# A change to a kernel

A Trainium2 kernel in Tile. Each change is traced through the code before it is run; then its result is given, and at the end why.

## The inputs

From the reference program:

~~~python
D_MODEL = 1024
BATCH = 1
SEQ = 256
DEPTH = 2
N_A_LAYERS = DEPTH // 2
N_B_LAYERS = DEPTH - N_A_LAYERS
DN_ALPHA = (2.0 * DEPTH) ** 0.25
DN_BETA = (8.0 * DEPTH) ** -0.25
LN_EPS = 1e-5
HEAD_NORM_EPS = 1e-6
MIX_WIDTH = D_MODEL
MEM_LEN = 256
MEM_HEADS = 4
MEM_HEAD_DIM = D_MODEL // 16
MEM_WIDTH = MEM_HEADS * MEM_HEAD_DIM
GLA_HEADS = 4
GLA_DV = (MIX_WIDTH - MEM_WIDTH) // GLA_HEADS
GLA_DK = GLA_DV // 2
GLA_GATE_RANK = 16
GLA_TAU = 16.0
GLA_CHUNK = 64
GLA_QK_WIDTH = GLA_HEADS * GLA_DK
GLA_V_WIDTH = GLA_HEADS * GLA_DV
DIL_PAIRS = ((128, 1), (512, 4), (2048, 16))
DIL_GROUPS = len(DIL_PAIRS)
DIL_SLOTS = 6
DIL_HEAD_DIM = (MIX_WIDTH - MEM_WIDTH) // DIL_SLOTS
DIL_BLOCK = 128
DIL_Q_WIDTH = DIL_GROUPS * DIL_SLOTS * DIL_HEAD_DIM
DIL_KV_WIDTH = DIL_SLOTS * DIL_HEAD_DIM
PEER_N_KEYS = 128
PEER_EXPERTS = PEER_N_KEYS * PEER_N_KEYS
PEER_HEADS = 8
PEER_TOPK = 16
PEER_QDIM = 256
PEER_HALF = PEER_QDIM // 2
PEER_TOKEN_BLOCK = 128
A_IN_WIDTH = A_M1
def setup_inputs(seed: int = 0) -> dict:
    key = jax.random.key(seed)
    ks = jax.random.split(key, 20)
    n = jax.random.normal
    D = D_MODEL
    return {
        'x': n(ks[0], (BATCH, SEQ, D), jnp.float32),
        'mem': n(ks[1], (BATCH, MEM_LEN, D), jnp.float32),
        'a_w_in': n(ks[2], (N_A_LAYERS, D, A_IN_WIDTH), jnp.float32) * D ** -0.5,
        'a_w_gate2': n(ks[3], (N_A_LAYERS, GLA_GATE_RANK, GLA_QK_WIDTH), jnp.float32) * GLA_GATE_RANK ** -0.5,
        'a_b_gate': 0.02 * n(ks[4], (N_A_LAYERS, GLA_QK_WIDTH), jnp.float32),
        'a_norm_g': 1.0 + 0.02 * n(ks[5], (N_A_LAYERS, GLA_V_WIDTH), jnp.float32),
        'b_w_in': n(ks[6], (N_B_LAYERS, D, B_IN_WIDTH), jnp.float32) * D ** -0.5,
        'shared_w_kv': n(ks[7], (D, 2 * DIL_KV_WIDTH), jnp.float32) * D ** -0.5,
        'w_mem_kv': n(ks[8], (DEPTH, D, 2 * MEM_WIDTH), jnp.float32) * D ** -0.5,
        'w_out': n(ks[9], (DEPTH, MIX_WIDTH, D), jnp.float32) * (MIX_WIDTH ** -0.5 * DN_BETA),
        'ln_mix_g': 1.0 + 0.02 * n(ks[10], (DEPTH, D), jnp.float32),
        'ln_mix_b': 0.02 * n(ks[11], (DEPTH, D), jnp.float32),
        'ln_ffn_g': 1.0 + 0.02 * n(ks[12], (DEPTH, D), jnp.float32),
        'ln_ffn_b': 0.02 * n(ks[13], (DEPTH, D), jnp.float32),
        'peer_w_q': n(ks[14], (DEPTH, D, PEER_HEADS * PEER_QDIM), jnp.float32) * D ** -0.5,
        'peer_sub_keys': n(ks[15], (DEPTH, 2, PEER_N_KEYS, PEER_HALF), jnp.float32) * PEER_HALF ** -0.5,
        'peer_u': n(ks[16], (DEPTH, PEER_EXPERTS, D), jnp.float32) * D ** -0.5,
        'peer_v': n(ks[17], (DEPTH, PEER_EXPERTS, D), jnp.float32) * (DN_BETA * PEER_HEADS ** -0.5),
    }
def setup_inputs(seed=0):
    import zlib
    import numpy as np
    out = dict(_drawn_inputs(seed))
    spreads = {}
    factors = {'a_b_gate': 8.0, 'a_norm_g': 22.514, 'mem': 2.753}
    for name, (base, spread) in spreads.items():
        noise = np.random.default_rng([zlib.crc32(name.encode()), seed]).standard_normal(out[name].shape)
        drawn = base * np.exp(spread * noise) if base else spread * noise
        out[name] = jnp.asarray(drawn.astype(out[name].dtype))
    for name, factor in factors.items():
        out[name] = (out[name] * factor).astype(out[name].dtype)
    return out
~~~

## The kernel

This version passes the check below. Parts that the changes do not touch are left out, as marked.

~~~python
import math
from contextlib import ExitStack
import concourse.bass as bass
import concourse.tile as tile
from concourse import mybir
from concourse.masks import make_identity
from concourse._compat import with_exitstack
F32 = mybir.dt.float32
F32R = mybir.dt.float32r
F16 = mybir.dt.float16
I32 = mybir.dt.int32
U32 = mybir.dt.uint32
AF = mybir.ActivationFunctionType
ALU = mybir.AluOpType
AX = mybir.AxisListType
PSUM = bass.MemoryType.PSUM
P = 128
D = 1024
T = 256
NT = 2
NC = 8
ALPHA = 4.0 ** 0.25
LN_EPS = 1e-5
HEAD_EPS = 1e-6
G_HEADS, G_DK, G_DV, G_RANK, G_CHUNK = 4, 96, 192, 16, 64
A_Q, A_K, A_V, A_R, A_G, A_M = 0, 384, 768, 1536, 2304, 2320
SLOTS = 6
HEADS, TOPK, KEYS = 8, 16, 128
CH = 32
RAW, SPL = 3, 4
LOAD, SPLIT = 2, 3
LATE = 3
MS, GA, DE = 1, 1, 4
BETW = 2
ABUF = 3
GSC = 2048.0
SLICE = 64
GHW = (1.14, 0.6, 0.6, 0.6)
class Trunk:
    def __init__(self, ctx, tc, args, out):
        self.ctx, self.tc, self.nc = ctx, tc, tc.nc
        self.a, self.out = args, out
        self.ev = []
        self.nw2 = self.nsplit = 0
        self.cons = ctx.enter_context(tc.tile_pool(name="cons", bufs=1))
        self.st = ctx.enter_context(tc.tile_pool(name="st", bufs=2))
        self.ps = ctx.enter_context(tc.tile_pool(name="ps", bufs=4, space=PSUM))
        self.dr = ctx.enter_context(tc.tile_pool(name="dr", bufs=1, space=bass.MemoryType.DRAM))
        self.pa = ctx.enter_context(tc.tile_pool(name="pa", bufs=1, space=PSUM))
    def do(self, f, *a):
        self.ev.append(("do", f, a, False, 0.0))
    def fill(self, weight, f, *a):
        self.ev.append(("do", f, a, True, weight))
    def free(self, k):
        self.ev.append(("free", k))
    def block(self, kind, src, use, part=0):
        self.ev.append(("blk", kind, src, use, part))
    def take(self):
        e, self.ev = self.ev, []
        return e
    @staticmethod
    def merge(main, side):
        whole = sum(e[4] for e in side)
        res, k, got = [], 0, 0.0
        for i, e in enumerate(main):
            res.append(e)
            while k < len(side) and got + side[k][4] / 2 <= (i + 1) * whole / len(main):
                got += side[k][4]
                res.append(side[k])
                k += 1
        return res + side[k:]
    @staticmethod
    def weave(main, plan):
        res, n = [], -1
        for e in main:
            res.append(e)
            if e[0] == "blk":
                n += 1
                for at, steps in plan:
                    if at == n:
                        res += steps
        return res
    def step(self, f, *a):
        return [("do", f, a, False, 0.0)]
    def drive(self, ev):
# ... lines 86 to 92 left out
        at = loaded = split = 0
        def load(upto):
            nonlocal loaded
            while loaded < min(len(loads), upto):
                raw[loaded] = self.load(loads[loaded][1], loads[loaded][2])
                loaded += 1
# ... lines 99 to 104 left out
        def splits(upto):
            nonlocal split
            while split < min(len(blocks), upto, caps[0] if caps else upto):
                load(unit[split] + 1)
                done[split] = self.split(*blocks[split][1:3], raw[unit[split]], blocks[split][4])
                split += 1
        self.ahead = lambda: load(RAW)
        post, later = None, None
        for e in ev:
# ... lines 114 to 132 left out
            post = e[3](*done.pop(at))
            at += 1
        while post or later:
            if later:
                later()
            later, post = (post() if post else None), None
    def load(self, kind, src):
        nc = self.nc
        r = self.st.tile([P, 2 * D], F32, name="raw", tag="raw", bufs=RAW)
        if kind[0] == "u":
            for i in range(4):
                nc.sync.dma_start(out=r[32 * i:32 * i + 32].rearrange("p (j c) -> p j c", c=256),
                                  in_=src[:, 256 * i:256 * i + 256].rearrange("(j p) c -> p j c", p=32))
            return r
        if kind in ("v", "vd"):
            n = src.shape[0] // P
            nc.sync.dma_start(out=r[:, :D * n].rearrange("p (b d) -> p b d", d=D),
                              in_=src.rearrange("(b p) d -> p b d", p=P))
            return r
        if kind == "vp":
            for i in range(4):
                nc.sync.dma_start(
                    out=r[32 * i:32 * i + 32].rearrange("p (c n) -> p c n", c=NC),
                    in_=src[256 * i:256 * i + 256].rearrange("(c q) n -> q c n", q=32))
            return r
        n = src.shape[1]
        r = r[:, :NC * n]
        nc.sync.dma_start(out=r.rearrange("p (c n) -> p c n", n=n), in_=src.rearrange("(c p) n -> p c n", p=P))
        return r
    def split(self, kind, src, r, part):
        nc = self.nc
        cols = kind in ("vp", "vq", "vc")
        if cols:
            n = src.shape[1] // (1 if kind == "vc" else 2)
            r = r.rearrange("p (c n) -> p c n", c=NC)[:, :, n * part:n * part + n]
        else:
            r = r[:, D * part:D * part + D]
        vector = kind[1:] == "d" or self.nsplit < 4
        self.nsplit += 1
        lo = (nc.vector if vector else nc.gpsimd).tensor_tensor
        if kind[0] == "u":
            l = self.st.tile([P, 8, 4, 32], F32R, name="ul", tag="sl", bufs=SPL)
            h = self.st.tile([P, 8, 4, 32], F32R, name="uh", tag="sh", bufs=SPL)
            t = self.st.tile([P, 8, 4, 32], F32, name="ut", tag="ut", bufs=2)
            nc.vector.transpose(t, r.rearrange("p (j c q) -> p c j q", j=4, c=NC))
            nc.scalar.activation(h, t, AF.Copy)
            lo(l, t, h, ALU.subtract)
            return h.rearrange("p c j q -> p c (j q)"), l.rearrange("p c j q -> p c (j q)")
        h = self.st.tile([P, D], F32R, name="vh", tag="sh", bufs=SPL)
        l = self.st.tile([P, D], F32R, name="vl", tag="sl", bufs=SPL)
        if cols:
            h, l = (x[:, :NC * n].rearrange("p (c n) -> p c n", c=NC) for x in (h, l))
        nc.scalar.activation(h, r, AF.Copy)
        lo(l, r, h, ALU.subtract)
        return h, l
    def mm3(self, out, sh, sl, mh, ml, start, stop, skip=False):
        mm = self.nc.tensor.matmul
        mm(out, lhsT=sh, rhs=mh, start=start, stop=False, skip_group_check=skip)
        mm(out, lhsT=sh, rhs=ml, start=False, stop=False, skip_group_check=skip)
        mm(out, lhsT=sl, rhs=mh, start=False, stop=stop, skip_group_check=skip)
    def w(self, shape=None, name="w"):
        return self.ps.tile(shape or [P, 512], F32, name=name, tag="w", bufs=4)
    def w2(self, shape=None, name="w2"):
        if "acc" in self.s:
            return self.w(shape, name)
        self.nw2 = (self.nw2 + 1) % 4
        return self.pa.tile(shape or [P, 512], F32, name=name, tag="acc%d%d" % divmod(self.nw2, 2), bufs=1)
    def proj_t(self, x, src, kind="vc", evac=None, part=0, late=False):
        def use(wh, wl):
            xh, xl = x()
            ps = self.w(name="pt")[:wh.shape[2], :T]
            for c in range(NC):
                self.mm3(ps, wh[:, c], wl[:, c], xh[:, c], xl[:, c], c == 0, c == NC - 1)
            return lambda: evac(ps) if late else (evac(ps), None)[1]
        self.block(kind, src, use, part)
    def proj_n(self, x, src, evac):
        hold = {}
        def use(part, wh, wl):
            xh, xl = x()
            wh = wh.rearrange("p (c n) -> p c n", n=256)
            wl = wl.rearrange("p (c n) -> p c n", n=256)
            for t in range(NT):
                if part == 0:
                    hold[t] = self.w(name="pn")
                for c in range(4):
                    k = 4 * part + c
                    self.mm3(hold[t][:, :256], xh[:, k, P * t:P * t + P], xl[:, k, P * t:P * t + P],
                             wh[:, c], wl[:, c], k == 0, k == NC - 1)
            if part:
                return lambda: ([evac(t, hold[t][:, :256]) for t in range(NT)], None)[1]
        for part in range(2):
            self.block("vn", src, lambda h, l, part=part: use(part, h, l), part)
    def consts(self):
        nc, c = self.nc, self.cons
        self.ident = c.tile([P, P], F32, name="ident")
        make_identity(nc, self.ident)
        self.places = c.tile([P, TOPK, TOPK], F16, name="places")
        nc.gpsimd.iota(self.places, pattern=[[1, TOPK], [0, TOPK]], base=0, channel_multiplier=0,
                       allow_small_or_imprecise_dtypes=True)
        self.eps_ln = c.tile([P, 1], F32, name="eps_ln")
        nc.vector.memset(self.eps_ln, LN_EPS)
        self.eps_hd = c.tile([P, 1], F32, name="eps_hd")
        nc.vector.memset(self.eps_hd, HEAD_EPS)
        self.keysT = c.tile([P, 2, P], F32, name="keysT")
        self.kmT = c.tile([P, 2, T], F32, name="kmT")
        self.vm = c.tile([P, NT, 256], F32, name="vm")
        self.away = self.dr.tile([P, CH, T], F32, name="away")
        self.spill = [self.dr.tile([T, D], F32, name=f"spill{i}") for i in range(3)]
    def root(self, s, v, scale, eps):
        n = v.shape[1]
        self.nc.scalar.activation(s[:, n:2 * n], v, AF.Sqrt, bias=eps, scale=scale)
    def newton(self, out, s, v, scale, eps):
        nc, n = self.nc, v.shape[1]
        ve, t, y = (s[:, n * k:n * k + n] for k in range(3))
        nc.vector.tensor_scalar(ve, v, scale, eps, op0=ALU.mult, op1=ALU.add)
        nc.vector.reciprocal(y, t)
        if n == 1:
            nc.vector.scalar_tensor_tensor(t, y, ve, y, op0=ALU.mult, op1=ALU.mult)
        else:
            nc.vector.tensor_tensor(t, y, y, ALU.mult)
            nc.vector.tensor_tensor(t, t, ve, ALU.mult)
        nc.vector.tensor_scalar(t, t, -0.5, 1.5, op0=ALU.mult, op1=ALU.add)
        nc.vector.tensor_tensor(out, y, t, ALU.mult)
    def pair(self, pool, tag):
        return (pool.tile([P, NC, T], F32R, name=tag + "h", tag=tag + "h", bufs=1),
                pool.tile([P, NC, T], F32R, name=tag + "l", tag=tag + "l", bufs=1))
    def transposed(self, dst, src, t):
        nc = self.nc
        h, l = dst
        ts = slice(P * t, P * t + P)
        for c in range(0, NC, 4):
            ps = self.w2([P, 4, P], name="tp")
            for k in range(4):
                nc.tensor.transpose(ps[:, k], src[:, P * (c + k):P * (c + k + 1)], self.ident)
            nc.scalar.activation(h[:, c:c + 4, ts], ps, AF.Copy)
            nc.vector.tensor_tensor(l[:, c:c + 4, ts], ps, h[:, c:c + 4, ts], ALU.subtract)
    def ln_load(self, g, b, n, tag):
        nc, s = self.nc, self.s
        if n == 0:
            r = s["ln"] = s["x"]
            s["squares"] = s["vv"].rearrange("p t d -> p (t d)")[:, :D]
        else:
            r = s["ln"] = self.pl.tile([P, 7, D], F32, name="rows", tag=tag, bufs=3 if tag == "big" else 1)
            s["squares"] = r[:, 6]
            for t in range(NT):
                nc.sync.dma_start(out=r[:, 2 + t], in_=self.spill[n - 1][P * t:P * t + P])
        nc.sync.dma_start(out=r[:, 0], in_=g.unsqueeze(0).to_broadcast([P, D]))
        nc.sync.dma_start(out=r[:, 1], in_=b.unsqueeze(0).to_broadcast([P, D]))
    def ln_parts(self, n, t):
        v = D if n == 1 else 256 * (2 if t == 0 else 3)
        return slice(0, v), slice(v, D)
    def ln_sums(self, n, t):
# ... lines 285 to 287 left out
        mv = s["mv", t] = self.cons.tile([P, 8], F32, name="mv", tag="mv", bufs=2)
# ... lines 289 to 298 left out
    def ln_side(self, n, t):
        nc, r, nm = self.nc, self.s["ln"], self.s["mv", t][:, 2:3]
        x, y, w = r[:, 2 + t], r[:, 4 + t], self.ln_parts(n, t)[1]
        nc.scalar.activation(y[:, w], x[:, w], AF.Identity, bias=nm)
        nc.gpsimd.tensor_tensor(y[:, w], y[:, w], r[:, 0, w], ALU.mult)
    def ln_root(self, n, t):
        nc, mv = self.nc, self.s["mv", t]
        rs = mv[:, 4:5]
        self.newton(rs, mv[:, 5:8], mv[:, 3:4], 1.0 / D, LN_EPS)
        y, w = self.s["ln"][:, 4 + t], self.ln_parts(n, t)[1]
        if n != 1:
            nc.scalar.activation(y[:, w], y[:, w], AF.Copy, scale=rs)
    def ln_norm(self, n, t):
        nc, s = self.nc, self.s
        r, mv = s["ln"], s.pop(("mv", t))
        x, y, b, rs = r[:, 2 + t], r[:, 4 + t], r[:, 1], mv[:, 4:5]
        v, w = self.ln_parts(n, t)
        if n % 2:
            if n != 1:
                nc.gpsimd.tensor_tensor(x[:, w], y[:, w], b[:, w], ALU.add)
            for p in [slice(0, 512), slice(512, v.stop)] if n == 3 and t else [v]:
                nc.vector.scalar_tensor_tensor(x[:, p], y[:, p], rs, b[:, p], op0=ALU.mult, op1=ALU.add)
            return
        x = x.rearrange("p (c i q) -> p i c q", c=8, q=32)
        for k in range(4):
            yk, bk = (a[:, 256 * k:256 * k + 256].rearrange("p (c q) -> p c q", q=32) for a in (y, b))
            if 256 * k < v.stop:
                nc.vector.scalar_tensor_tensor(x[:, k], yk, rs, bk, op0=ALU.mult, op1=ALU.add)
            else:
                nc.gpsimd.tensor_tensor(x[:, k], yk, bk, ALU.add)
    def ln_turn(self, n, t):
        r = self.s["ln"]
        if t == 0:
            self.xT = self.pair(self.cons, "xT")
        self.transposed(self.xT, r[:, 2 + t], t)
    def ln_out(self, n, t):
        nc, r = self.nc, self.s["ln"]
        y = r[:, 2 + t]
        if n % 2 == 0:
            y = r[:, 4 + t]
            nc.scalar.activation(y.rearrange("p (i c q) -> p c i q", c=8, q=32),
                                 r[:, 2 + t].rearrange("p (c i q) -> p c i q", c=8, q=32), AF.Copy)
        for w in ([slice(0, 512), slice(512, D)] if n == 3 and t else [slice(0, D)]):
            nc.sync.dma_start(out=(self.out[0] if n == 3 else self.spill[n])[P * t:P * t + P, w], in_=y[:, w])
    def finish(self, n, between=None):
        self.do(self.ln_sums, n, 0)
        if n != 1:
            self.do(self.ln_side, n, 0)
        self.do(self.ln_root, n, 0)
        self.do(lambda: [f() for f in self.s.pop("late")])
        self.do(self.ln_sums, n, 1)
        self.do(self.ln_norm, n, 0)
        if n != 1:
            self.do(self.ln_side, n, 1)
        if n == 3:
            self.do(self.ln_out, n, 0)
        self.do(self.ln_root, n, 1)
        self.do(self.ln_norm, n, 1)
        self.do(self.s.pop, "acc")
        if n < 3:
            turns = [("do", self.ln_turn, (n, t), False, 0.0) for t in range(NT)]
            if between:
                head = self.take()
                between()
                self.ev = head + self.weave(self.take(), [(BETW, turns)])
            else:
                self.ev += turns[:1]
                self.free(1)
                self.ev += turns[1:]
                self.free(2)
            self.do(self.ln_out, n, 0)
        self.do(self.ln_out, n, 1)
    def acc(self):
        return [[self.pa.tile([P, 512], F32, name=f"acc{t}{k}", tag=f"acc{t}{k}", bufs=1)
                 for k in range(2)] for t in range(NT)]
    def row_blocks(self, lhs, src, i, n, part=0, kind="v"):
        mm = self.nc.tensor.matmul
        first, last = i == 0, i == n - 1
        def tile(ah, al, vh, vl, t):
            acc = self.s["acc"][t]
            steps = [(a, v, k, st, sp)
                     for a, v, st, sp in ((ah, vh, first, False), (ah, vl, False, False), (al, vh, False, last))
                     for k in range(2)]
            if last:
                steps.sort(key=lambda e: e[2])
            for a, v, k, st, sp in steps:
                mm(acc[k], lhsT=a[:, P * t:P * t + P], rhs=v[:, 512 * k:512 * k + 512], start=st, stop=sp)
        def use(vh, vl):
            ah, al = lhs()
            tile(ah, al, vh, vl, 0)
            if i == n - LATE:
                one = self.cons.tile([P, 1], F32, name="one", tag="one", bufs=1)
                self.nc.scalar.activation(one, self.eps_ln, AF.Sqrt)
            if i < n - LATE:
                tile(ah, al, vh, vl, 1)
            else:
                self.s.setdefault("late", []).append(lambda: tile(ah, al, vh, vl, 1))
        self.block(kind, src, use, part)
    def mem_start(self, x, pair):
        s = self.s
        s["memT"] = pair
        for t in range(NT):
            self.transposed(pair, x[:, t], t)
    def mem_kv(self, l):
        nc, s = self.nc, self.s
        W = self.a["w_mem_kv"][l]
        for j in range(2):
            self.proj_t(lambda: s["memT"], W[:, :256], kind="vq", part=j,
                        evac=lambda ps, j=j: nc.scalar.activation(self.kmT[:, j], ps, AF.Copy))
        self.proj_n(lambda: s["memT"], W[:, 256:512],
                    lambda t, ps: nc.scalar.activation(self.vm[:, t], ps, AF.Copy))
    def mem_q(self, W):
        nc, s = self.nc, self.s
        def evac(j, ps):
            if j == 0:
                s["qmT"] = self.pl.tile([P, 2, T], F32, name="qmT")
            nc.scalar.activation(s["qmT"][:, j], ps, AF.Copy)
        for j in range(2):
            self.proj_t(lambda: self.xT, W, kind="vq", part=j, evac=lambda ps, j=j: evac(j, ps))
    def mem_attn(self, at):
        nc, s = self.nc, self.s
        def softmax(h):
            pl = self.pl
            j, b = divmod(h, 2)
            b *= 64
            sc = self.w2([P, NT, T], name="ms")
            for t in range(NT):
                nc.tensor.matmul(sc[:, t], lhsT=s["qmT"][b:b + 64, j, P * t:P * t + P],
                                 rhs=self.kmT[b:b + 64, j], start=True, stop=True)
            mx = pl.tile([P, 3, NT], F32, name="mmx", tag="mmx", bufs=2)
            nc.vector.tensor_reduce(mx[:, 0], sc, AX.X, ALU.max, negate=True)
            nc.vector.tensor_scalar(mx[:, 0], mx[:, 0], 0.125, None, op0=ALU.mult)
            p = pl.tile([P, NT, T], F32, name="mp", tag="mp", bufs=4)
            for t in range(NT):
# ... lines 433 to 435 left out
            for t in range(NT):
                nc.vector.tensor_scalar(p[:, t], p[:, t], mx[:, 2, t:t + 1], None, op0=ALU.mult)
            s["mp", h] = p
        def turn(h):
            p = s.pop(("mp", h))
            pt = self.w2([P, NT, T], name="mpt")
            for m in range(NT):
                for t in range(NT):
                    nc.tensor.transpose(pt[:, m, P * t:P * t + P], p[:, t, P * m:P * m + P], self.ident)
            pT = s["mpT", h] = self.pl.tile([P, NT, T], F32, name="mpT", tag="mpT", bufs=2)
            nc.scalar.activation(pT, pt, AF.Copy)
        def mix(j):
            po = self.w2(name="mo")
            for h in (2 * j, 2 * j + 1):
                pT = s.pop(("mpT", h))
                b = 64 * (h % 2)
                for m in range(NT):
                    nc.tensor.matmul(po[b:b + 64, :T], lhsT=self.vm[:, m, 64 * h:64 * h + 64], rhs=pT[:, m],
                                     start=m == 0, stop=m == 1)
            self.to_cat(6 + j, po[:, :T])
        return ([(at + h, self.step(softmax, h)) for h in range(4)]
                + [(at + 4, self.step(turn, 0) + self.step(turn, 1)), (at + 5, self.step(mix, 0)),
                   (at + 6, self.step(turn, 2) + self.step(turn, 3)), (at + 7, self.step(mix, 1))])
    def cat(self):
        s = self.s
        if "catT" not in s:
            s["catT"] = self.pair(self.pl, "mcT")
        return s["catT"]
    def to_cat(self, c, src):
        nc = self.nc
        h, l = self.cat()
        nc.scalar.activation(h[:, c], src, AF.Copy)
        nc.vector.tensor_tensor(l[:, c], src, h[:, c], ALU.subtract)
    def keys(self, l):
        nc = self.nc
        sk = self.pl.tile([P, 2, P], F32, name="sk")
        nc.sync.dma_start(out=sk, in_=self.a["peer_sub_keys"][l].rearrange("p n e -> n p e"))
        ps = self.w2([P, 2, P], name="kt")
        for p in range(2):
            nc.tensor.transpose(ps[:, p], sk[:, p], self.ident)
        nc.scalar.activation(self.keysT, ps, AF.Copy)
    def w_out(self, l):
        s, a = self.s, self.a
        def start():
            s["acc"] = self.acc()
            self.ln_load(a["ln_mix_g"][l], a["ln_mix_b"][l], 2 * l, "rows")
        self.do(start)
        for i, c in enumerate((6, 7, 0, 1, 2, 3, 4, 5)):
            self.row_blocks(lambda c=c: (s["catT"][0][:, c], s["catT"][1][:, c]),
                            a["w_out"][l, P * (c - i % 2):P * (c - i % 2) + 2 * P], i, NC, i % 2)
    def layer_a(self):
        nc, s, a = self.nc, self.s, self.a
        W = a["a_w_in"][0]
        xT = lambda: self.xT
        H = G_HEADS
        def start():
            pl = self.pl
            r = s["x"] = pl.tile([P, 6, D], F32, name="rows")
# ... lines 494 to 497 left out
            s["w2"] = pl.tile([G_RANK, 384], F32, name="w2")
            nc.sync.dma_start(out=s["w2"], in_=a["a_w_gate2"][0])
            s["bg"] = pl.tile([1, 384], F32, name="bg")
            nc.sync.dma_start(out=s["bg"], in_=a["a_b_gate"])
            s["one"] = pl.tile([1, P], F32, name="one")
            nc.vector.memset(s["one"], 1.0)
            tri = s["tri"] = pl.tile([P, P], F32, name="tri")
# ... lines 505 to 511 left out
            s["gT"] = pl.tile([G_RANK, T], F32, name="gT")
            s["cum"] = pl.tile([G_DK, H, T], F32, name="cum")
            for n in ("ep", "em", "ee"):
                s[n] = pl.tile([G_DK, H, T], F32, name=n)
            s["ken"] = pl.tile([P, NT, H, G_DK], F32, name="ken")
            s["vv"] = pl.tile([P, NT, 768], F32, name="vv")
            s["rr"] = pl.tile([P, NT, 768], F32, name="rr")
            s["o"] = pl.tile([P, NT, 768], F32, name="o")
            s["at"] = pl.tile([P, NT, H, P], F32, name="at")
            s["S"] = pl.tile([G_DK, H, 3, G_DV], F32, name="S")
            s["L"] = pl.tile([P, NT, 384], F32, name="L")
            s["ng"] = pl.tile([P, 768], F32, name="ng")
        self.do(start)
        def more():
            for t in range(NT):
                nc.sync.dma_start(out=s["x"][:, 4 + t], in_=a["mem"][0, P * t:P * t + P])
        def norm_g():
            nc.sync.dma_start(out=s["ng"], in_=a["a_norm_g"][0].unsqueeze(0).to_broadcast([P, 768]))
        self.proj_t(xT, W[:, A_G:A_G + G_RANK], evac=lambda ps: nc.scalar.activation(s["gT"], ps, AF.Copy))
        def gate():
            e = self.pl.tile([P, NT, 384], F32, name="lse")
            ps = [self.w2(name="gp")[:, :384] for t in range(NT)]
            for t in range(NT):
                nc.tensor.matmul(ps[t], lhsT=s["gT"][:, P * t:P * t + P], rhs=s["w2"], start=True, stop=False)
                nc.tensor.matmul(ps[t], lhsT=s["one"], rhs=s["bg"], start=False, stop=True)
                nc.scalar.activation(e[:, t], ps[t], AF.Abs)
            nc.scalar.activation(e, e, AF.Exp, scale=-1.0)
            nc.scalar.activation(e, e, AF.Ln, bias=1.0)
            for t in range(NT):
                nc.vector.scalar_tensor_tensor(s["L"][:, t], ps[t], 0.0, e[:, t], op0=ALU.min, op1=ALU.subtract)
        def decay():
# ... lines 543 to 558 left out
            dec = s["dec"] = self.pl.tile([G_DK, 4 * H], F32, name="dec")
            nc.vector.tensor_copy(dec.unsqueeze(2),
                                  s["ep"].rearrange("p h (n c) -> p (h n) c", c=G_CHUNK)[:, :, G_CHUNK - 1:])
        def qk(h, ps, is_q):
            if is_q:
                nc.vector.scalar_tensor_tensor(s["ep"][:, h], ps, G_DK ** -0.5, s["ep"][:, h],
                                               op0=ALU.mult, op1=ALU.mult)
            else:
                nc.vector.tensor_tensor(s["ee"][:, h], ps, s["ee"][:, h], ALU.mult)
                nc.vector.tensor_tensor(s["em"][:, h], ps, s["em"][:, h], ALU.mult)
# ... lines 569 to 578 left out
        def attn(t):
            ps = self.w2([P, H, P], name="ga")
            for h in range(H):
                nc.tensor.matmul(ps[:, h], lhsT=s["em"][:, h, P * t:P * t + P],
                                 rhs=s["ep"][:, h, P * t:P * t + P], start=True, stop=True)
            nc.gpsimd.memset(s["at"][:, t], 0.0)
            for h in range(H):
                nc.vector.copy_predicated(s["at"][:, t, h], s["tri"].bitcast(U32), ps[:, h])
        def ken(t):
            ps = self.w2(name="kn")[:, :384].rearrange("p (h k) -> p h k", h=H)
            for h in range(H):
                nc.tensor.transpose(ps[:, h], s["ee"][:, h, P * t:P * t + P], self.ident[:G_DK, :G_DK])
            nc.scalar.activation(s["ken"][:, t], ps, AF.Copy)
# ... lines 592 to 608 left out
        def outs(t, h2):
# ... lines 610 to 612 left out
                nc.tensor.matmul(ps[:, k], lhsT=s["at"][:, t, h], rhs=s["vv"][:, t, G_DV * h:G_DV * h + G_DV],
                                 start=True, stop=False, skip_group_check=True)
# ... lines 615 to 621 left out
            ss = self.pl.tile([P, 5, 2], F32, name="ss", tag="ss", bufs=2)
# ... lines 623 to 631 left out
        def mixT(c):
            ps = self.w2(name="mx")
            for t in range(NT):
                nc.tensor.transpose(ps[:, P * t:P * t + P], s["o"][:, t, P * c:P * c + P], self.ident)
            self.to_cat(c, ps[:, :T])
        def silu(t, ps, j):
            r = s["rr"][:, t, 256 * j:256 * j + 256]
            nc.scalar.activation(r, ps, AF.Silu)
            nc.gpsimd.tensor_tensor(r, r, s["ng"][:, 256 * j:256 * j + 256], ALU.mult)
# ... lines 641 to 643 left out
        step = self.step
# ... lines 645 to 654 left out
    def layer_b(self):
        nc, s, a = self.nc, self.s, self.a
        W, KV = a["b_w_in"][0], a["shared_w_kv"]
        xT = lambda: self.xT
        def masks(t):
            pl, n = self.pl, P * (t + 1)
            m = s["mask", t] = pl.tile([P, 3, n], F32, name=f"mask{t}")
            d = pl.tile([P, T], I32, name="mi", tag="mi", bufs=2)[:, :n]
            nc.gpsimd.iota(d, pattern=[[-1, n]], base=P * t, channel_multiplier=1)
            nc.gpsimd.memset(m[:, 0], 0.0)
            nc.gpsimd.affine_select(out=m[:, 0], in_=m[:, 0], pattern=[[1, n]],
                                    compare_op=ALU.is_ge, fill=-1e30, base=P - P * t, channel_multiplier=-1)
            for g, dil in ((1, 4), (2, 16)):
                r = pl.tile([P, T], I32, name="mr", tag="mr", bufs=2)[:, :n]
                nc.vector.tensor_scalar(r, d, dil - 1, None, op0=ALU.bitwise_and)
                nc.vector.tensor_scalar(m[:, g], r, 0, -1e30, op0=ALU.not_equal, op1=ALU.mult)
        def causal(t):
            m, n = s["mask", t], P * (t + 1)
            for g in range(3):
                nc.gpsimd.affine_select(out=m[:, g], in_=m[:, g], pattern=[[-1, n]],
                                        compare_op=ALU.is_ge, fill=-1e30, base=P * t, channel_multiplier=1)
        def start():
            pl = self.pl
            s["kT"] = pl.tile([P, SLOTS, T], F32, name="kT")
            s["vv"] = pl.tile([P, NT, 768], F32, name="vv")
# ... lines 680 to 687 left out
        def q_evac(j, g, ps):
            if g == 0:
                s["q", j] = self.pl.tile([P, 3, T], F32, name="qs", tag="qs", bufs=3)
            nc.scalar.activation(s["q", j][:, g], ps, AF.Copy)
        def scores(j, t):
# ... lines 693 to 703 left out
            sm = pl.tile([P, 3, T], F32, name="sm", tag="sm", bufs=2)
            sm = sm.rearrange("p g s -> p (g s)")[:, :3 * n].rearrange("p (g s) -> p g s", g=3)
            mx = pl.tile([P, 6], F32, name="dmx", tag="dmx", bufs=3)
# ... lines 707 to 723 left out
        def turn(j):
            ps = self.w2([P, 3, P], name="dt")
            p0, p1 = s.pop(("p", j, 0)), s.pop(("p", j, 1))
            nc.tensor.transpose(ps[:, 0], p0, self.ident)
            for k in range(2):
                nc.tensor.transpose(ps[:, 1 + k], p1[:, P * k:P * k + P], self.ident)
            pT = s["pT", j] = self.pl.tile([P, 3, P], F32, name="dpT", tag="dpT", bufs=2)
            nc.scalar.activation(pT, ps, AF.Copy)
        def mix(j):
            pT = s.pop(("pT", j))
            po = self.w2(name="do")
            v = lambda k: s["vv"][:, k, P * j:P * j + P]
            nc.tensor.matmul(po[:, 0:P], lhsT=v(0), rhs=pT[:, 0], start=True, stop=True)
            nc.tensor.matmul(po[:, P:T], lhsT=v(0), rhs=pT[:, 1], start=True, stop=False)
            nc.tensor.matmul(po[:, P:T], lhsT=v(1), rhs=pT[:, 2], start=False, stop=True)
            self.to_cat(j, po[:, :T])
# ... lines 740 to 744 left out
        step = self.step
# ... lines 746 to 754 left out
    def peer(self, l):
        nc, s, a = self.nc, self.s, self.a
        U, V = a["peer_u"][l], a["peer_v"][l]
        Wq = a["peer_w_q"][l]
        def start():
            pl = self.pl
            big = pl.tile([P, CH * T], F32, name="scr", tag="big", bufs=3)
# ... lines 762 to 765 left out
            s["gates"] = pl.tile([P, 4, T], F16, name="gates")
            s["io"] = pl.tile([P, P, 4], F16, name="io")
# ... lines 768 to 779 left out
        def q_evac(k, ps):
            qT = self.pl.tile([P, 2, T], F32, name="qT", tag="ah", bufs=ABUF)[:, 0]
            nc.scalar.activation(qT, ps, AF.Copy)
            def late():
                sp = self.w([P, NT, P], name="sp")
                for t in range(NT):
                    nc.tensor.matmul(sp[:, t], lhsT=qT[:, P * t:P * t + P], rhs=self.keysT[:, k % 2],
                                     start=True, stop=True)
                nc.scalar.activation(s["sc"][:, :, k], sp, AF.Copy)
            return late
# ... lines 790 to 794 left out
        def top(group, n):
            for vals, idx, x in group:
                if n == 2:
                    nc.vector.match_replace(x, vals[:, 0:8], x, -3e38)
                    continue
                o = slice(8, 16) if n > 2 else slice(0, 8)
                if n in (0, 3):
                    nc.vector.max(vals[:, o], x)
                else:
                    nc.vector.max_index(idx[:, o], vals[:, o], x)
        def route1(t, k, n):
            r = s["r"]
            top([(r["tv"][:, j], r["ti"][:, j], s["sc"][:, t, j]) for j in (k, k + 1)], n)
        def route2(t):
            r = s["r"]
            nc.vector.tensor_copy(r["tf"], r["ti"])
            tv = r["tv"].rearrange("p (h a) i -> p h a i", a=2)
            c = s["cand"].rearrange("p h (i j) -> p h i j", i=16)
            nc.vector.tensor_tensor(c, tv[:, :, 0].unsqueeze(3).to_broadcast([P, 8, 16, 16]),
                                    tv[:, :, 1].unsqueeze(2).to_broadcast([P, 8, 16, 16]), ALU.add)
        def route3(t, h, n):
            r = s["r"]
            top([(r["bv"][:, j], r["bj"][:, j], s["cand"][:, j]) for j in (h, h + 1)], n)
        def route4(t):
            r = s["r"]
            w, bv, ij = r["w"], r["bv"], r["ij"]
            nc.vector.tensor_tensor(w[:, 0], bv, bv[:, :, 0:1].to_broadcast([P, 8, 16]), ALU.subtract)
            nc.scalar.activation(w[:, 0], w[:, 0], AF.Exp)
            nc.vector.tensor_scalar(ij[:, 0], r["bj"], 4, None, op0=ALU.logical_shift_right)
            nc.vector.tensor_scalar(ij[:, 1], r["bj"], 15, None, op0=ALU.bitwise_and)
            nc.vector.tensor_copy(r["at"], ij)
        def spread(p, h):
            tf = s["r"]["tf"].rearrange("p (h a) i -> p h a i", a=2)
            nc.scalar.activation(s["idx"][:, p, h:h + 4], tf[:, h:h + 4, p].unsqueeze(3).to_broadcast([P, 4, 16, 16]),
                                 AF.Copy)
        def route5(t, p, k):
            r = s["r"]
            look = s["look"]
            if k == 0:
                nc.vector.tensor_tensor(look, r["at"][:, p].unsqueeze(2).to_broadcast([P, 8, 16, 16]),
                                        self.places[:, None].to_broadcast([P, 8, 16, 16]), ALU.is_equal)
            elif k == 1:
                nc.vector.tensor_tensor(look, look, s["idx"][:, p], ALU.mult)
            else:
                for n in (8, 4, 2):
                    nc.vector.tensor_tensor(look[:, :, :n], look[:, :, :n], look[:, :, n:2 * n], ALU.add)
                nc.vector.tensor_tensor(r["w"][:, 1 + p], look[:, :, 0], look[:, :, 1], ALU.add)
        def route6(t):
            r = s["r"]
            w, n = r["w"], r["n"]
            nc.vector.tensor_reduce(n[:, 0], w[:, 0], AX.X, ALU.add)
            nc.vector.reciprocal(n[:, 1], n[:, 0])
            nc.vector.tensor_tensor(w[:, 0], w[:, 0], n[:, 1].unsqueeze(2).to_broadcast([P, 8, 16]), ALU.mult)
        def route7(t):
            w = s["r"]["w"]
            ps = self.w([P, 3, P], name="rt")
            for k in range(3):
                nc.tensor.transpose(ps[:, k], w[:, k].rearrange("p a b -> p (a b)"), self.ident)
            g = s["gates"][:, :, P * t:P * t + P]
            nc.scalar.activation(g[:, 0], ps[:, 0], AF.Copy, scale=GSC)
            nc.vector.scalar_tensor_tensor(g[:, 1], ps[:, 0], GSC, g[:, 0], op0=ALU.mult, op1=ALU.subtract)
            nc.scalar.activation(g[:, 2:4], ps[:, 1:3], AF.Copy)
# ... lines 857 to 873 left out
        def away(k, hp):
            e = self.pl.tile([P, 2, T], F32, name="hs", tag="ah", bufs=ABUF)
            nc.scalar.activation(e, hp, AF.Gelu)
            nc.scalar.dma_start(out=self.away[:, k - 1:k + 1], in_=e)
        def back():
            g = s["gh", 3] = self.pl.tile([P, CH, T], F32, name="gh3", tag="big", bufs=3)
            for k in range(0, CH, 8):
                nc.scalar.dma_start(out=g[:, k:k + 8], in_=self.away[:, k:k + 8])
        def h_use(i, uh, ul):
            c, k = divmod(i, CH)
            if k == 0 and c < 3:
                s["gh", c] = self.pl.tile([P, CH, T], F32, name=f"gh{c}", tag="big", bufs=3)
# ... lines 886 to 903 left out
        GT, GS = 16, 8
        def g_hot(half, t0, k):
# ... lines 906 to 908 left out
            def of(k, n):
                return g[:, k].unsqueeze(2).to_broadcast([P, n4, n, 4])
            if k == 0:
                ob = self.pl.tile([P, n4, P, 4], F16, name="ob", tag="ob", bufs=2)
                nc.vector.tensor_tensor(ob, of(3, P), io.to_broadcast([P, n4, P, 4]), ALU.is_equal)
                s["hot", half, t0] = ob, self.pl.tile([P, 2, n4, 64, 4], F16, name="oa", tag="oa", bufs=2)
# ... lines 915 to 921 left out
        def g_sum(half, t0):
            a, b = t0 // GT * GT, t0 % GT // 4
            ob, oa = s["hot", half, a]
            ps = self.w2([P, GS, 64], name="gg")
            for k in range(GS):
                u, v = b + k // 4, k % 4
                for j in range(2):
                    nc.tensor.matmul(ps[:, k], lhsT=ob[:, u, :, v], rhs=oa[:, j, u, :, v], start=j == 0, stop=j == 1)
            s["gg", half, t0] = ps
        def g_mul(half, t0):
            ps = s.pop(("gg", half, t0))
            for c in range(2):
                g = ps[:, :, 32 * c:32 * c + 32].rearrange("p t a -> p a t")
                if half and c and t0 < 2 * SLICE:
                    u, v = divmod(t0, SLICE)
                    if v == 0:
                        s["kept", u] = self.cons.tile([P, CH, SLICE], F32, name="kept", tag="xTh" if u else "xTl", bufs=1)
                    nc.scalar.activation(s["kept", u][:, :, v:v + GS], g, AF.Copy)
                    continue
                gh = s["gh", 2 * half + c][:, :, t0:t0 + GS]
                nc.vector.tensor_tensor(gh, gh, g, ALU.mult)
        def g_kept(u, k):
            gh = s["gh", 3][:, k:k + 8, SLICE * u:SLICE * u + SLICE]
            nc.vector.tensor_tensor(gh, gh, s["kept", u][:, k:k + 8], ALU.mult)
        e_g = []
        for half in range(2):
            hot = [(half, t0, k) for t0 in range(0, T, GT) for k in range(4)]
            def heat(n):
                for _ in range(min(n, len(hot))):
                    self.fill(GHW[hot[0][2]], g_hot, *hot.pop(0))
            heat(4)
            for t0 in range(0, T, GT):
# ... lines 954 to 963 left out
            e_g.append(self.take())
        def a_split(i):
            c, k = divmod(i, CH)
            if i == 0:
                s["acc"] = self.acc()
            if l == 0 and i == 3 * CH + 6:
                self.mem_start(*s.pop("mem"))
            if l == 0 and i == 3 * CH + 2:
                x = self.st.tile([P, 2 * D], F32, name="memx", tag="raw", bufs=RAW)
                x = x.rearrange("p (t d) -> p t d", t=NT)
                nc.sync.dma_start(out=x, in_=a["mem"][0].rearrange("(t p) d -> p t d", p=P))
                pair = self.pl.tile([P, 2, NC, T], F32R, name="memT1", tag="big", bufs=3)
                s["mem"] = x, (pair[:, 0], pair[:, 1])
            if i == 3 * CH:
                self.ln_load(a["ln_ffn_g"][l], a["ln_ffn_b"][l], 2 * l + 1, "big")
            g = s["gh", c][:, k:k + 2]
            h = self.pl.tile([P, 2, T], F32R, name="ah", tag="ah", bufs=ABUF)
            lo = self.st.tile([P, 4, T], F32R, name="al", tag="ut", bufs=2)[:, :2]
            nc.scalar.activation(h, g, AF.Copy, scale=1.0 / GSC)
            nc.vector.scalar_tensor_tensor(lo, g, 1.0 / GSC, h, op0=ALU.mult, op1=ALU.subtract)
            for n in range(2):
                s["a", i + n] = (h[:, n], lo[:, n])
        e_v = []
        for c in range(4):
            for k in range(CH):
# ... lines 989 to 993 left out
                j = P * (i // 2 * 2)
                self.row_blocks(lambda i=i: s.pop(("a", i)), V[j:j + 2 * P], i, 128, i % 2,
                                "vd" if (i % 2 if c > 1 else i % 4) else "v")
            e_v.append(self.take())
        ev = e_q[:9] + self.merge(e_q[9:] + e_h[0] + e_h[1], e_r)
        ev += self.merge(e_h[2] + e_h[3][:-1], e_g[0]) + e_h[3][-1:]
        n = len(e_v[1]) // 4
        ev += self.merge(e_v[0] + [("do", back, (), True, 0.0)] + e_v[1][:n], e_g[1])
        ev += self.merge(e_v[1][n:-2], e_g[2]) + e_v[1][-2:]
        ev += e_v[2] + e_v[3]
        self.finish(2 * l + 1, (lambda: self.mem_kv(1)) if l == 0 else None)
        return ev + self.take()
    def phase(self, name, ev):
        hold = {}
        def enter():
            hold["cm"] = self.tc.tile_pool(name=name, bufs=1, reuse_waits="tile")
            self.pl = hold["cm"].__enter__()
        def leave():
            hold["cm"].__exit__(None, None, None)
            self.s.clear()
        return [("do", enter, (), False, 0.0)] + ev + [("do", leave, (), False, 0.0)]
    def build(self):
        self.s = {}
        ev = [("do", self.consts, (), False, 0.0)]
        for p in ("a", "p0", "b", "p1"):
            if p == "a":
                ev += self.phase("pha", self.layer_a())
            elif p == "b":
                ev += self.phase("phb", self.layer_b())
            else:
                ev += self.phase(p, self.peer(int(p[1])))
        with self.tc.manual_schedule():
            self.drive(ev)
@with_exitstack
def trunk(ctx: ExitStack, tc: tile.TileContext, out: bass.AP, **args):
    Trunk(ctx, tc, args, out).build()
_INS = ['x', 'mem', 'a_w_in', 'a_w_gate2', 'a_b_gate', 'a_norm_g', 'b_w_in', 'shared_w_kv', 'w_mem_kv', 'w_out',
        'ln_mix_g', 'ln_mix_b', 'ln_ffn_g', 'ln_ffn_b', 'peer_w_q', 'peer_sub_keys', 'peer_u', 'peer_v']
_OUTS = [((1, 256, 1024), 'float32')]
def kernel(**inputs):
# ... lines 1034 to 1040 left out
    for name in _INS:
        a = _np.ascontiguousarray(inputs[name])
        arrays[f"in_{name}_dram"] = a
        args[name] = nc.dram_tensor(f"in_{name}_dram", a.shape, _mybir.dt.from_np(a.dtype),
                                    kind="ExternalInput").ap()
    for i, (shape, dtype) in enumerate(_OUTS):
        dt = _mybir.dt.from_np(_np.dtype(dtype))
        args["out"] = nc.dram_tensor(f"out_{i}_dram", shape, dt, kind="ExternalOutput").ap()
# ... lines 1049 to 1054 left out
~~~

## The check

Each version is built for the chip and then run in the instruction-level simulator with its race detector on. The run must end, and the outputs must be finite and agree with the reference within bounds. A version can fail by a data race, a semaphore race, a deadlock, NaN or inf, wrong values, a read of memory that it has not written, or a refusal by the build. The simulator fills memory that was never written with NaN and refuses most reads of bytes that still belong to an earlier tile. Tile gives a tile its slot at its first write; tiles of one tag take their slots in the order in which the code first writes them, while other ready work may be reordered; a deadlock over slots is found when the kernel is built. The race detector takes semaphore waits and drains, with what follows from them, as order. Queue order serves between TensorE's matmuls and transposes, except in the row-tile case below; on another engine it does not order a compute instruction's write after an earlier compute instruction's read, whatever the distance. It also counts as data races, when nothing orders them, two engines on one PSUM bank and 32-partition quadrant, reads included; two matmuls from different row tiles of one tiling mode into one bank and quadrant; and two Pool instructions in which different Q7 cores both read or both write the same 16 partitions, the cores being counted from each operand's start partition. A wait on an engine's compute instruction covers its earlier compute instructions. Most reads of SBUF or PSUM bytes last written under another tensor's name are refused, padding included.

## Change 1, to the kernel above

~~~diff
--- before.py
+++ after.py
@@ -32,6 +32,7 @@
 LATE = 3
 MS, GA, DE = 1, 1, 4
 BETW = 2
+WARM = (16, 5)
 ABUF = 3
 GSC = 2048.0
 SLICE = 64
@@ -161,6 +162,9 @@
         return r
     def split(self, kind, src, r, part):
         nc = self.nc
+        if kind[0] == "f":
+            return (r.rearrange("p (c n) -> p c n", c=NC)[:, :, P * part:P * part + P] if kind == "fq" else
+                    r[:, D * part:D * part + D].rearrange("p (c n) -> p c n", c=4)), None
         cols = kind in ("vp", "vq", "vc")
         if cols:
             n = src.shape[1] // (1 if kind == "vc" else 2)
@@ -247,12 +251,15 @@
         nc.vector.tensor_scalar(ve, v, scale, eps, op0=ALU.mult, op1=ALU.add)
         nc.vector.reciprocal(y, t)
         if n == 1:
-            nc.vector.scalar_tensor_tensor(t, y, ve, y, op0=ALU.mult, op1=ALU.mult)
+            nc.vector.tensor_scalar(t, y, ve, y, op0=ALU.mult, op1=ALU.mult)
         else:
             nc.vector.tensor_tensor(t, y, y, ALU.mult)
             nc.vector.tensor_tensor(t, t, ve, ALU.mult)
         nc.vector.tensor_scalar(t, t, -0.5, 1.5, op0=ALU.mult, op1=ALU.add)
-        nc.vector.tensor_tensor(out, y, t, ALU.mult)
+        if n == 1:
+            nc.vector.tensor_scalar(out, t, y, None, op0=ALU.mult)
+        else:
+            nc.vector.tensor_tensor(out, y, t, ALU.mult)
     def pair(self, pool, tag):
         return (pool.tile([P, NC, T], F32R, name=tag + "h", tag=tag + "h", bufs=1),
                 pool.tile([P, NC, T], F32R, name=tag + "l", tag=tag + "l", bufs=1))
@@ -326,6 +333,10 @@
                 nc.vector.scalar_tensor_tensor(x[:, k], yk, rs, bk, op0=ALU.mult, op1=ALU.add)
             else:
                 nc.gpsimd.tensor_tensor(x[:, k], yk, bk, ALU.add)
+    def warm(self, n):
+        ps, h = self.w(name="warm"), self.s["catT"][0]
+        for k in range(n):
+            self.nc.tensor.matmul(ps, lhsT=h[:, 0, :P], rhs=h[:, 0:2], start=True, stop=True)
     def ln_turn(self, n, t):
         r = self.s["ln"]
         if t == 0:
@@ -346,6 +357,8 @@
             self.do(self.ln_side, n, 0)
         self.do(self.ln_root, n, 0)
         self.do(lambda: [f() for f in self.s.pop("late")])
+        if n % 2 == 0:
+            self.do(self.warm, WARM[0])
         self.do(self.ln_sums, n, 1)
         self.do(self.ln_norm, n, 0)
         if n != 1:
@@ -363,6 +376,7 @@
                 self.ev = head + self.weave(self.take(), [(BETW, turns)])
             else:
                 self.ev += turns[:1]
+                self.do(self.warm, WARM[1])
                 self.free(1)
                 self.ev += turns[1:]
                 self.free(2)
@@ -399,6 +413,15 @@
         s["memT"] = pair
         for t in range(NT):
             self.transposed(pair, x[:, t], t)
+    def mem_turn(self, x, dst):
+        nc = self.nc
+        self.s["memT"] = dst
+        for t in range(NT):
+            for c in range(0, NC, 4):
+                ps = self.w2([P, 4, P], name="tp")
+                for k in range(4):
+                    nc.tensor.transpose(ps[:, k], x[:, t, P * (c + k):P * (c + k + 1)], self.ident)
+                nc.scalar.activation(dst[:, c:c + 4, P * t:P * t + P], ps, AF.Copy)
     def mem_kv(self, l):
         nc, s = self.nc, self.s
         W = self.a["w_mem_kv"][l]
@@ -407,6 +430,29 @@
                         evac=lambda ps, j=j: nc.scalar.activation(self.kmT[:, j], ps, AF.Copy))
         self.proj_n(lambda: s["memT"], W[:, 256:512],
                     lambda t, ps: nc.scalar.activation(self.vm[:, t], ps, AF.Copy))
+    def mem_kv_plain(self, l):
+        nc, s, mm = self.nc, self.s, self.nc.tensor.matmul
+        W, hold = self.a["w_mem_kv"][l], {}
+        def use_k(j, r):
+            ps = self.w(name="pt")[:, :T]
+            for c in range(NC):
+                mm(ps, lhsT=r[:, c], rhs=s["memT"][:, c], start=c == 0, stop=c == NC - 1)
+            return lambda: (nc.scalar.activation(self.kmT[:, j], ps, AF.Copy), None)[1]
+        def use_v(part, r):
+            for t in range(NT):
+                if part == 0:
+                    hold[t] = self.w(name="pn")
+                for c in range(4):
+                    k = 4 * part + c
+                    mm(hold[t][:, :256], lhsT=s["memT"][:, k, P * t:P * t + P], rhs=r[:, c],
+                       start=k == 0, stop=k == NC - 1)
+            if part:
+                return lambda: ([nc.scalar.activation(self.vm[:, t], hold[t][:, :256], AF.Copy)
+                                 for t in range(NT)], None)[1]
+        for j in range(2):
+            self.block("fq", W[:, :256], lambda r, _, j=j: use_k(j, r), j)
+        for part in range(2):
+            self.block("fn", W[:, 256:512], lambda r, _, part=part: use_v(part, r), part)
     def mem_q(self, W):
         nc, s = self.nc, self.s
         def evac(j, ps):
@@ -454,8 +500,8 @@
                                      start=m == 0, stop=m == 1)
             self.to_cat(6 + j, po[:, :T])
         return ([(at + h, self.step(softmax, h)) for h in range(4)]
-                + [(at + 4, self.step(turn, 0) + self.step(turn, 1)), (at + 5, self.step(mix, 0)),
-                   (at + 6, self.step(turn, 2) + self.step(turn, 3)), (at + 7, self.step(mix, 1))])
+                + [(at + 5, self.step(turn, 0) + self.step(turn, 1)), (at + 7, self.step(mix, 0)),
+                   (at + 8, self.step(turn, 2) + self.step(turn, 3)), (at + 10, self.step(mix, 1))])
     def cat(self):
         s = self.s
         if "catT" not in s:
@@ -967,13 +1013,12 @@
             if i == 0:
                 s["acc"] = self.acc()
             if l == 0 and i == 3 * CH + 6:
-                self.mem_start(*s.pop("mem"))
+                self.mem_turn(*s.pop("mem"))
             if l == 0 and i == 3 * CH + 2:
                 x = self.st.tile([P, 2 * D], F32, name="memx", tag="raw", bufs=RAW)
                 x = x.rearrange("p (t d) -> p t d", t=NT)
                 nc.sync.dma_start(out=x, in_=a["mem"][0].rearrange("(t p) d -> p t d", p=P))
-                pair = self.pl.tile([P, 2, NC, T], F32R, name="memT1", tag="big", bufs=3)
-                s["mem"] = x, (pair[:, 0], pair[:, 1])
+                s["mem"] = x, self.pl.tile([P, NC, T], F32, name="memT1", tag="big", bufs=3)
             if i == 3 * CH:
                 self.ln_load(a["ln_ffn_g"][l], a["ln_ffn_b"][l], 2 * l + 1, "big")
             g = s["gh", c][:, k:k + 2]
@@ -1001,7 +1046,7 @@
         ev += self.merge(e_v[0] + [("do", back, (), True, 0.0)] + e_v[1][:n], e_g[1])
         ev += self.merge(e_v[1][n:-2], e_g[2]) + e_v[1][-2:]
         ev += e_v[2] + e_v[3]
-        self.finish(2 * l + 1, (lambda: self.mem_kv(1)) if l == 0 else None)
+        self.finish(2 * l + 1, (lambda: self.mem_kv_plain(1)) if l == 0 else None)
         return ev + self.take()
     def phase(self, name, ev):
         hold = {}
~~~

### Trace

1. The diff, hunk by hunk.
- `WARM = (16, 5)`: two counts.
- `split`: kinds "fq" and "fn" return a view of the `raw` tile unsplit, plus `None`.
- `newton`: for `n == 1`, two VectorE instructions become `tensor_scalar` with pointer scalars in `mv`.
- `warm`: new; one PSUM tile of tag "w", `n` matmuls reading `s["catT"][0]`.
- `finish`: `warm(16)` for even `n`; `warm(5)` in the `else` branch, ahead of `free(1)`.
- `mem_turn`: new; transposes into `w2` tiles, copies into `dst`.
- `mem_kv_plain`: new; F32 matmuls on `raw` views and `memT`, tag "w", writing `kmT` and `vm`.
- `mem_attn`: `turn` and `mix` steps move to `at + 5`, `7`, `8`, `10`.
- `a_split`: `mem_turn` replaces `mem_start`; `memT1` becomes one F32 `[P, NC, T]` tile, tag "big".
- `peer`: `between` becomes `mem_kv_plain(1)`.

2. `split` shapes. `W[:, :256]` is 1024 × 256. `load` for "fq" or "fn": `kind[0]` is not "u", the kind is not "v", "vd" or "vp", so the last branch loads `r[:, :NC * 256]`, 2048 columns, as (c n) with c = 8. "fq" gives `[P, 8, 128]` at columns `128 * part`. "fn" gives `r[:, 1024 * part: ...]` as `[P, 4, 256]`, chunks `4 * part` to `4 * part + 3`. In `use_v`, `k = 4 * part + c` runs 0..3, then 4..7, which matches. `e[3](*done.pop(at))` passes two values to `lambda r, _`. All 2048 columns are written by the DMA.

3. Lifetime of `raw`. Before the change a `raw` slot was released once `split` had run; now it is held until the matmuls of the block's `use`. `RAW = 3`, `LOAD, SPLIT = 2, 3`. Can a fourth load be written before the readers of the first? The four blocks need two loads if parts share a unit. How `loads`, `unit` and `caps` are formed, and how far `load` runs ahead, is in the left-out lines of `drive`. What is printed: `splits` calls `load(unit[split] + 1)`, with several blocks of lookahead. With two blocks per unit, three blocks ahead of `at` span at most units u, u+1, u+2: at block fq part 1 (unit A) the splits reach fn 0, fn 1 (unit B) and the first block of `layer_b` (unit C). That is three live slots, equal to `bufs=RAW`. `self.ahead = lambda: load(RAW)` is capped at index 3 and does nothing this late. A further lookahead by `LOAD` would be a DMA on the sync queue waiting on matmuls that do not depend on that queue again, unless `ln_out` stores behind it feed them; they do not. No cycle follows from the printed lines.

4. `newton`, `n == 1`. `ve`, `t`, `y` are `[P, 1]` F32 columns of `mv[:, 5:8]`. `tensor_scalar(t, y, ve, y, mult, mult)` gives y·ve·y, as before. Both pointers are F32; the Trainium skill, page "DVE: scalar operands, raw-bit mode, write accounting and state across instructions", requires two pointer scalars of one instruction to share a dtype, which holds. `tensor_scalar(out, t, y, None, mult)` is t·y. `y` is written by `reciprocal(y, t)` in the same tile, so Tile tracks the read-after-write.

5. Which calls reach `warm`? `warm(16)`: n = 0 and 2. `warm(5)`: `n < 3` with no `between`; n = 1 has `between`, n = 3 is excluded, so again 0 and 2. In both phases `catT` exists, since `w_out` reads it, and `s.clear()` comes only at `leave`. `h[:, 0, :P]` is `[128, 128]` F32R; `h[:, 0:2]` is `[128, 2, 256]`, contiguous 512 columns; `ps` is `[128, 512]` F32, one bank. Chunks 0 and 1 are written by `to_cat` before `w_out` row blocks use them. The output is 2-D and the moving operand 3-D with the same element count; whether the builder accepts this form the Trainium skill does not say.

6. PSUM of `warm`. Each matmul has `start=True, stop=True` over the whole bank. Tag "w" lives in pool `ps` (4 banks), the accumulators in pool `pa` (4 banks), so `first_mm` clears no bits of `acc`. The Trainium skill, page "PSUM — Partial Sum Buffer", states that matmuls complete in program order; all use the full 128 rows, so the repeated writes are ordered. Nobody reads `ps`; its slot frees after the last write. The next tile in that slot starts with `start=True` or a transpose. No "w" tile is held open at that point, the last `row_blocks` having used only `acc`.

7. `warm(5)` and `free(1)`. The reads of `catT` come before `free(1)`, whose handling is left out of `drive`. The pool `pl` exits at `leave`, after these matmuls, with `reuse_waits="tile"`, so the next owner of those bytes waits on them. A `self.w` tile is taken after `s.pop("acc")`; `ln_turn` then uses `pa` tags, disjoint banks.

8. `mem_turn`. At `i = 102`, `"acc" in s`, so `w2` yields tag "w". For t = 0, 1 and c = 0, 4 the copies cover `dst[:, 0:8, 0:256]` completely, under the name `memT1`, before `use_k` reads `memT[:, c]`. The tile shrinks from 16 KiB to 8 KiB per partition in the same tag, and the order of first writes in "big" is unchanged. Only ScalarE reads the bank now.

9. `mem_kv_plain` arithmetic. `use_k`: lhsT `[128, 128]`, rhs `[128, 256]`, both F32, eight accumulations into `ps[:, :256]`, giving `kmT[:, j]`. `use_v`: `hold[0]`, `hold[1]` in separate banks, start at k = 0, stop at k = 7. Blocks 0..3 are fq0, fq1, fn0, fn1; `BETW = 2` puts the turns after fn0, and they use `pa` tags because `acc` is popped. Live "w" tiles: at most two "pt" and two "pn", four of four. Plain F32 is at least as exact as the three-term split.

10. `mem_attn` offsets. `weave` drops a step whose `at` exceeds the last block index. `MS, GA, DE = 1, 1, 4` suggest a small `at`, but the calls and block counts are left out. If `at + 10` overshot, `catT` chunk 7 would be unwritten. From the printed widths, layer A projects 2576 columns and layer B over 4000, at most 128 columns' worth per block, so about twenty blocks or more exist; whether all stand in the woven list is not printed.

11. Slots under the new offsets. "mp" has 4 bufs for 4 heads. "mpT" has 2: turn 0, 1 at +5, released by `mix(0)` at +7, turn 2, 3 at +8, `mix(1)` at +10. The order is kept. `w2` rotates over four single-slot `acc` tags; `sc`, `pt` and `po` are each read within their own step. A tile held across steps by `scores` or `outs` could meet the shifted rotation; those lines are left out, and the printed steps `attn`, `ken`, `turn`, `mix`, `mixT` all consume their tile at once.

12. Weighing. No fault is certain from the printed lines. The riskiest new access is TensorE reading `raw` directly, closed by `load(unit[split] + 1)` against `bufs=RAW`. Next come the 3-D moving operand in `warm` (a build refusal) and `at + 10`. The forecast is a pass.

Verdict before the run: it passes the check (chance of passing: 66 in 100).

### Result

The version passed the check. It also gave the right result on a Trainium2 chip.

## Why change 1 passed

A near version read memory that it had not written, or went out of bounds:

~~~text
RuntimeError: Attempt to read data for sbuf tensor xTh_1536 (id: 152) accessed memory that's potentially conflicting with
  - xTh_113 (line 264, id: 21)
~~~

From that version to this one:

~~~diff
--- before.py
+++ after.py
@@ -335,7 +335,7 @@
                 nc.gpsimd.tensor_tensor(x[:, k], yk, bk, ALU.add)
     def warm(self, n):
-        ps = self.w(name="warm")
+        ps, h = self.w(name="warm"), self.s["catT"][0]
         for k in range(n):
-            self.nc.tensor.matmul(ps, lhsT=self.xT[0][:, 0, :P], rhs=self.xT[0][:, 0:2], start=True, stop=True)
+            self.nc.tensor.matmul(ps, lhsT=h[:, 0, :P], rhs=h[:, 0:2], start=True, stop=True)
     def ln_turn(self, n, t):
         r = self.s["ln"]
~~~

The new read most exposed to unwritten bytes is the operand of `warm`. `rhs=h[:, 0:2]` spans two chunks of all 256 token columns. The line `h = self.s["catT"][0]` keeps it right: `to_cat` writes `h[:, c]` whole from `ps[:, :T]` or `po[:, :T]` before the `w_out` row blocks that read chunks 0 and 1, and both `warm` calls come after those blocks.

The near version read `self.xT[0][:, 0:2]`. In `finish`, `warm(WARM[1])` stands between `turns[:1]` and `turns[1:]`. `ln_turn` with `t == 0` runs `self.xT = self.pair(self.cons, "xT")`, tag `xTh`, `bufs=1`, so the new tile takes the old tile's slot. `transposed` then writes only `ts = slice(0, 128)`. Columns 128 to 255 still belong to the earlier tile.

That fits the message: `xTh_1536` read over bytes of `xTh_113`. It names no instruction; the reader is likely `warm(5)` at `n = 0`. `warm(16)` precedes the new `pair` and reads the old tile.

The rule comes from the check and the message: most reads of bytes last written under another tensor's name are refused, this matmul operand's among them, even when the result goes unused. `pair` and `ln_turn` also stand in the passing kernel, where no printed reader of `self.xT` comes between the two turns. Nothing reads the warm-up output, so harm on a chip is unlikely for the near version (no chip run of it is shown).

The trace in hindsight. The forecast was right. Step 5 decided it: chunks 0 and 1 of `catT` are fully written before either `warm`. Step 12 ranked `raw` as riskiest and did not list the writer of the `warm` operand, where the near version broke.

Steps 3, 7, 10 and 11 rested on left-out lines (`drive`, `free`, the `mem_attn` calls, `scores`, `outs`); step 7 also guessed what `reuse_waits="tile"` does, and step 9's accuracy claim had no source. The pass settles these doubts for this build: three `raw` slots suffice, the 3-D moving operand builds, `at + 10` is reached, and plain F32 stays within bounds.

To carry over. When dummy warm-up matmuls are inserted, check that every byte of their operands is already written under the current tile's name at each insertion point. A `bufs=1` tag that is reallocated and filled in halves is only half owned between the two fills.
